# A change to a kernel

A Trainium2 kernel in Tile for eight cores. Each change is traced through the code before it is run; then its result is given, and at the end why.

## The inputs

From the reference program:

~~~python
D_MODEL = 2048
BATCH = 1
SEQ = 256
DEPTH = 1
HEAD_DIM = 128
DIL_GROUPS = ((128, 1), (512, 4), (2048, 16))
HEADS_PER_DIL_GROUP = 4
N_HEADS_A = HEADS_PER_DIL_GROUP * len(DIL_GROUPS)
N_HEADS_B = 4
WIDTH_A = N_HEADS_A * HEAD_DIM
WIDTH_B = N_HEADS_B * HEAD_DIM
A_OUT = HEADS_PER_DIL_GROUP * HEAD_DIM
D_IN = 3 * WIDTH_A + 3 * WIDTH_B + 2 * D_MODEL
D_FF = 5632
CONV_WIDTH = 3
PLE_DIM = 256
BLOCK = 128
RMS_EPS = 1e-6
ALIBI_MAX = 8.0
kernel_name = 'hybrid_dilated_stickbreak_convffn'
_drawn_inputs = setup_float32
def setup_float32(seed: int = 0) -> dict:
    key = jax.random.key(0)
    ks = jax.random.split(key, 20)
    f32 = jnp.float32
    def nrm(k, shape, scale):
        return jax.random.normal(k, shape, f32) * scale
    def gain(k):
        return 1.0 + 0.05 * jax.random.normal(k, (DEPTH, D_MODEL), f32)
    return {
        'x': nrm(ks[0], (BATCH, SEQ, D_MODEL), 1.0),
        'p': nrm(ks[1], (DEPTH, BATCH, SEQ, PLE_DIM), 1.0),
        'g_mix_pre': gain(ks[2]),
        'w_in': nrm(ks[3], (DEPTH, D_MODEL, D_IN), D_MODEL ** -0.5),
        'w_branch_a': nrm(ks[4], (DEPTH, A_OUT, D_MODEL), A_OUT ** -0.5),
        'w_branch_b': nrm(ks[5], (DEPTH, WIDTH_B, D_MODEL), WIDTH_B ** -0.5),
        'w_out': nrm(ks[6], (DEPTH, D_MODEL, D_MODEL), D_MODEL ** -0.5),
        'g_mix_post': gain(ks[7]),
        'g_ffn_pre': gain(ks[8]),
        'w_up': nrm(ks[9], (DEPTH, D_MODEL, 2 * D_FF), D_MODEL ** -0.5),
        'conv_w': nrm(ks[10], (DEPTH, CONV_WIDTH, 2 * D_FF), CONV_WIDTH ** -0.5),
        'conv_b': nrm(ks[11], (DEPTH, 2 * D_FF), 0.01),
        'w_down': nrm(ks[12], (DEPTH, D_FF, D_MODEL), D_FF ** -0.5),
        'g_ffn_post': gain(ks[13]),
        'w_ple_in': nrm(ks[14], (DEPTH, PLE_DIM, D_MODEL), PLE_DIM ** -0.5),
        'w_ple_gate': nrm(ks[15], (DEPTH, D_MODEL, D_MODEL), D_MODEL ** -0.5),
    }
def setup_float32(seed=0):
    import zlib
    import numpy as np
    out = dict(_drawn_inputs(seed))
    spreads = {}
    factors = {'conv_b': 7.201}
    for name, (base, spread) in spreads.items():
        noise = np.random.default_rng([zlib.crc32(name.encode()), seed]).standard_normal(out[name].shape)
        drawn = base * np.exp(spread * noise) if base else spread * noise
        out[name] = __import__('jax').numpy.asarray(drawn.astype(out[name].dtype))
    for name, factor in factors.items():
        out[name] = (out[name] * factor).astype(out[name].dtype)
    return out
def setup_inputs():
    return {k: jnp.asarray(v).astype(jnp.bfloat16) for k, v in setup_float32(0).items()}
~~~

## The kernel

This version passes the check below. Lines that stand in the diff are not repeated here, as marked.

~~~python
import numpy as np
from concourse import mybir, bass
from concourse.libnrt import PhysicalAddress, get_dma_mask_from_physical, logical_to_physical_core_id
ACT = mybir.ActivationFunctionType
OP = mybir.AluOpType
BF = mybir.dt.bfloat16
F32 = mybir.dt.float32
I32 = mybir.dt.int32
AX = mybir.AxisListType
GROUP = [list(range(8))]
P = 128
S = 256
D = 2048
KT = D // P
FF = 5632
FFC = FF // 8
NFT = 6
EPS = 1e-6
SCALE = 128 ** -0.5
ALL8 = ("core_a", "core_b", "hbm")
def input_shard_spec():
    return {
        "w_branch_a": (None, None, ALL8),
        "w_branch_b": (None, None, ALL8),
        "w_out": (None, None, ALL8),
        "w_down": (None, None, ALL8),
        "w_ple_in": (None, None, ALL8),
        "w_ple_gate": (None, None, ALL8),
        "g_mix_post": (None, ALL8),
        "g_ffn_post": (None, ALL8),
    }
def _targets(arm):
    me = arm.logical % 8
    slot = int(arm) // 128
    res = []
    for r in range(8):
        ph = logical_to_physical_core_id(arm.logical - me + r, slot, trn_type="TRN2")
        res.append((PhysicalAddress.from_phys(ph), get_dma_mask_from_physical(arm.pa.phys, ph)))
    return me, res
def kernel(tc, ins, outs):
    nc = tc.nc
    x = ins["x"][0]
    out = outs[0][0]
    heads = np.arange(12)
    slopes = 2.0 ** (-8.0 * (heads + 1) / 12.0)
    tab = np.zeros((8, P, 8), np.float32)
    for r in range(8):
        role, jj = r % 4, r // 4
        j = 2 * jj + (role if role < 2 else 0)
        for g in range(3):
            tab[r, :, g] = -slopes[4 * g + j]
        tab[r, :, 3] = 1.0 if role < 2 else 0.0
        tab[r, :, 4] = 0.0 if role < 2 else 1.0
    tab_dram = nc.inline_tensor(tab, name="rank_table")
    from contextlib import ExitStack
    with ExitStack() as es:
        sb = es.enter_context(tc.sbuf_pool(name="sb", bufs=1))
        ps = es.enter_context(tc.psum_pool(name="ps", bufs=1))
# ... lines 59 to 64 stand in the diff
            nc.sync.dma_start(out=xtm[b], in_=x[b * P:(b + 1) * P, :])
        gst = tile([16, P], BF, "gst")
        nc.scalar.dma_start(out=gst[:], in_=ins["g_mix_pre"][0].rearrange("(t p) -> t p", p=P))
# ... lines 68 to 133 stand in the diff
        nc.gpsimd.affine_select(out=identf[:], in_=identf[:], compare_op=OP.is_equal, fill=0.0, base=0,
                                pattern=[[-1, P]], channel_multiplier=1)
        nc.vector.tensor_copy(ident[:], identf[:])
        onesf = tile([P, P], F32, "onesf")
        nc.vector.memset(onesf[:], 1.0)
        zz = tile([P, 256], F32, "zz")
        nc.gpsimd.memset(zz[:], 0.0)
# ... lines 141 to 167 stand in the diff
        nc.tensor.transpose(gps[:], gst[:], ident[0:16, 0:16])
        gmp = tile([P, 16], F32, "gmp")
        nc.vector.tensor_copy(gmp[:], gps[:])
# ... lines 171 to 185 stand in the diff
        def rsqrt_mean(src, name):
            ms = tile([P, 1], F32, name + "_ms")
            nc.vector.tensor_scalar(ms[:], src, 1.0 / D, EPS, OP.mult, OP.add)
            r = tile([P, 1], F32, name)
            nc.gpsimd.tensor_tensor(r[:], ms[:], nh[:], OP.pow)
            return r
        R0p = psum([P, S], F32, "R0p", "st", 1)
        for b in range(2):
            r = rsqrt_mean(ssx[:, b:b + 1], f"r0_{b}")
            dg = tile([P, P], F32, f"dg0_{b}", "dg", 2)
            nc.vector.tensor_scalar(dg[:], identf[:], r[:], None, OP.mult)
            nc.tensor.matmul(R0p[:, b * P:(b + 1) * P], lhsT=onesf[:], rhs=dg[:], start=True, stop=True)
        R0 = tile([P, S], F32, "R0")
        nc.scalar.activation(R0[:], R0p[:], ACT.Copy)
        own = [tile([P, 2, S], BF, f"own{u}") for u in range(3)]
        R0b = R0[:].unsqueeze(1).to_broadcast([P, 2, S])
        for u in range(3):
            acc = psum([P, 2, S], F32, f"qacc{u}", "acc", 3)
            for h in range(2):
                for k in range(KT):
                    nc.tensor.matmul(acc[:, h, :], lhsT=wq[u][:, k, h * P:(h + 1) * P], rhs=xg[:, k, :],
                                     start=(k == 0), stop=(k == KT - 1))
            nc.vector.tensor_tensor(own[u][:], acc[:], R0b, OP.mult)
        with tc.collective(replica_groups=GROUP, shared_outs=[qkv[:]], sems=1, stream="q") as cc:
            (sem,) = cc.sems
            for arm in tc.SwitchCoreId([mybir.EngineType.Pool], n=512):
                me, tg = _targets(arm)
                role, b0 = me % 4, me - me % 4
                for u in range(3):
                    for h in range(2):
                        if role < 3:
                            dst, to = qkv[:, role, u, :], b0 + h
                        else:
                            dst, to = qkv[:, u, 0, :], b0 + 3 - h
                        pa, mask = tg[to]
                        cc.remote_dma(dst, own[u][:, h, :], remote_sem=sem, pid=pa.pnc, routing_id=pa.rid,
                                      dma_engine_mask=mask)
                inc = 0
                for r in range(b0, b0 + 4):
                    src_slot = r
                    for u in range(3):
                        for h in range(2):
                            to = b0 + h if r % 4 < 3 else b0 + 3 - h
                            if to == me:
# ... lines 230 to 254 stand in the diff
            sp = psum([P, 3, 256], F32, f"sp{n}", "s", 1)
            for g in range(3):
                nc.tensor.matmul(sp[:, g, 0:kl], lhsT=qkv[:, 0, g, qs], rhs=qkv[:, 1, g, 0:kl], start=True, stop=True)
            sc = tile([P, 3, kl], F32, f"sc{n}", ("Z0", "J")[n])
            nc.vector.scalar_tensor_tensor(sc[:], sp[:, :, 0:kl], SCALE, bias[:, :, off:off + kl], OP.mult, OP.add)
            th = tile([P, kl], F32, f"th{n}", f"Z{1 + 7 * n}")
            nc.scalar.activation(th[:], sp[:, 0, 0:kl], ACT.Tanh, scale=SCALE * 0.5)
            nm = tile([P, 1], F32, f"nm{n}")
            nc.vector.tensor_reduce(nm[:], sc[:].rearrange("p g k -> p (g k)"), AX.X, OP.max, negate=True)
            pr = tile([P, 3, kl], BF, f"pr{n}", f"Z{6 + 7 * n}")
            l = tile([P, 1], F32, f"l{n}")
            nc.scalar.activation(pr[:].rearrange("p g k -> p (g k)"), sc[:].rearrange("p g k -> p (g k)"), ACT.Exp,
                                 bias=nm[:], accum_out=l[:])
            sg = tile([P, kl], F32, f"sg{n}", f"Z{2 + 7 * n}")
            nc.vector.scalar_tensor_tensor(sg[:], th[:], 1.0, bmh[:, off:off + kl], OP.add, OP.mult)
            sn = tile([P, kl], F32, f"sn{n}", f"Z{3 + 7 * n}")
            nc.vector.tensor_scalar(sn[:], sg[:], -1.0, 1.0, OP.mult, OP.add)
            cp = tile([P, kl + 1], F32, f"cp{n}", f"Z{4 + 7 * n}")
            nc.gpsimd.memset(cp[:, kl:kl + 1], 1.0)
            nc.vector.tensor_tensor_scan(cp[:, 0:kl][:, ::-1], sn[:, ::-1], zz[:, 0:kl], 1.0, OP.mult, OP.add)
            wb = tile([P, kl], F32, f"wb{n}", f"Z{5 + 7 * n}")
            nc.vector.scalar_tensor_tensor(wb[:], sg[:], rt[:, 4:5], cp[:, 1:kl + 1], OP.mult, OP.mult)
            rl = tile([P, 1], F32, f"rl{n}")
            nc.vector.reciprocal(rl[:], l[:])
            nc.vector.tensor_scalar(rl[:], rl[:], rt[:, 3:4], None, OP.mult)
            nc.vector.scalar_tensor_tensor(pr[:, 0, :], pr[:, 0, :], rl[:], wb[:], OP.mult, OP.add)
            nc.vector.tensor_scalar(pr[:, 1:3, :], pr[:, 1:3, :], rl[:], None, OP.mult)
            nb = n + 1
            pp = psum([P, 3 * nb, P], BF, f"pp{n}", "tr", 2)
            pt = tile([P, 3 * nb, P], BF, f"pt{n}", f"Z{7 + 7 * n}")
            for g in range(3):
                for b in range(nb):
                    nc.tensor.transpose(pp[:, g * nb + b, :], pr[:, g, b * P:(b + 1) * P], ident[:])
            nc.scalar.activation(pt[:], pp[:], ACT.Copy)
            yp = psum([P, P], F32, f"yp{n}", "acc", 3)
            for g in range(3):
                for b in range(nb):
                    nc.tensor.matmul(yp[:], lhsT=vt[:, g, b, :], rhs=pt[:, g * nb + b, :],
                                     start=(g == 0 and b == 0), stop=(g == 2 and b == nb - 1))
            yo = tile([P, P], BF, f"yo{n}")
            nc.vector.tensor_copy(yo[:], yp[:])
            ya = tile([P, 8, P], BF, f"yall{n}")
            with tc.collective(replica_groups=GROUP, shared_outs=[ya[:]], sems=1, stream=n) as cc:
# ... lines 298 to 308 stand in the diff
                for t in range(2):
                    for h in range(4):
                        nc.tensor.matmul(bp[:, ab, t, :], lhsT=wbr[:, ab, h, t * P:(t + 1) * P], rhs=yall[n][:, slots[h], :],
                                         start=(h == 0), stop=(h == 3))
            gy = tile([P, 2, 2, P], F32, f"gy{n}")
            nc.vector.tensor_tensor(gy[:], bp[:], gates[:, :, :, qs], OP.mult)
            mo = tile([P, 2, P], BF, f"mo{n}")
            nc.vector.tensor_tensor(mo[:], gy[:, 0], gy[:, 1], OP.add)
            mall = tile([P, 8, 2, P], BF, f"mall{n}", f"M{n}")
            with tc.collective(replica_groups=GROUP, shared_outs=[mall[:]], sems=1, stream=n) as cc:
                (sem,) = cc.sems
                inc = cc.remote_dma_broadcast_einops(mall[:], mo[:], remote_sem=sem, repeat="R p t f -> S p R t f")
                cc.wait_inc(sem, inc, acquire=[mall[:]])
            mp = psum([P, 256], F32, f"mp{n}", "acc", 3)
            for k in range(KT):
                nc.tensor.matmul(mp[:], lhsT=mall[:, k // 2, k % 2, :], rhs=wo[:, k, :], start=(k == 0), stop=(k == KT - 1))
            pay = tile([P, 132], F32, f"pay{n}")
            stf = pay[:, 128:132]
            payb = pay[:, 0:128].bitcast(BF)
            yt = tile([P, 256], BF, f"ytm{n}")
            nc.vector.tensor_tensor(yt[:], mp[:], gb[:, 0, :], OP.mult)
            jk = tile([P, 256], BF, f"jka{n}", "jk", 2)
            nc.scalar.activation(jk[:], mp[:], ACT.Square, accum_out=stf[:, 0:1])
            jk = tile([P, 256], BF, f"jkb{n}", "jk", 2)
            nc.scalar.activation(jk[:], yt[:], ACT.Square, accum_out=stf[:, 1:2])
            jk = tile([P, 256], BF, f"jkc{n}", "jk", 2)
            nc.vector.scalar_tensor_tensor(jk[:], yt[:], 2.0, xo[:, n, :], OP.mult, OP.mult, accum_out=stf[:, 2:3])
            nc.vector.memset(stf[:, 3:4], 0.0)
            tp = psum([P, 2, P], BF, f"ytp{n}", "tr", 2)
            for t in range(2):
                nc.tensor.transpose(tp[:, t, :], yt[:, t * P:(t + 1) * P], ident[:])
            nc.scalar.activation(payb, tp[:].rearrange("p t f -> p (t f)"), ACT.Copy)
            yg = tile([P, 8, 132], F32, f"yg{n}", f"M{n}")
            with tc.collective(replica_groups=GROUP, shared_outs=[yg[:]], sems=1, stream=n) as cc:
                (sem,) = cc.sems
                inc = cc.remote_dma_broadcast_einops(yg[:], pay[:], remote_sem=sem, repeat="R p f -> S p R f")
                cc.wait_inc(sem, inc, acquire=[yg[:]])
            st = tile([P, 4], F32, f"st{n}")
            nc.vector.tensor_reduce(st[:], yg[:, :, 128:132].rearrange("p r s -> p s r"), AX.X, OP.add)
            r1 = rsqrt_mean(st[:, 0:1], f"r1_{n}")
            dg = tile([P, P], F32, f"dg1_{n}", "dg", 2)
            nc.vector.tensor_scalar(dg[:], identf[:], r1[:], None, OP.mult)
            Rp = psum([P, 2, P], F32, f"R1p{n}", "st", 1)
            nc.tensor.matmul(Rp[:, 0, :], lhsT=onesf[:], rhs=dg[:], start=True, stop=True)
            R1 = tile([P, P], BF, f"R1_{n}")
            nc.vector.tensor_copy(R1[:], Rp[:, 0, :])
            ht = tile([P, KT, P], BF, f"h1_{n}")
            yv = yg[:, :, 0:128].bitcast(BF).rearrange("p r (t f) -> p r t f", t=2)
            for q in range(4):
                ks = slice(q * 4, q * 4 + 4)
                nc.vector.tensor_tensor(ht[:, ks, :].rearrange("p (r t) f -> p r t f", t=2), yv[:, q * 2:q * 2 + 2],
                                        R1[:].unsqueeze(1).unsqueeze(1).to_broadcast([P, 2, 2, P]), OP.mult)
                nc.vector.tensor_tensor(ht[:, ks, :], ht[:, ks, :], xT[:, ks, qs], OP.add)
            sh = tile([P, 1], F32, f"sh{n}")
            nc.vector.tensor_scalar(sh[:], st[:, 1:2], r1[:], st[:, 2:3], OP.mult, OP.add)
            nc.vector.tensor_scalar(sh[:], sh[:], r1[:], ssx[:, n:n + 1], OP.mult, OP.add)
            r2 = rsqrt_mean(sh[:], f"r2_{n}")
            dg = tile([P, P], F32, f"dg2_{n}", "dg", 2)
            nc.vector.tensor_scalar(dg[:], identf[:], r2[:], None, OP.mult)
            Rp2 = psum([P, 2, P], F32, f"R2p{n}", "st", 1)
# ... lines 369 to 396 stand in the diff
            if kind == "g":
# ... lines 398 to 451 stand in the diff
            for a in range(2):
                nc.tensor.transpose(ptp[:, a, b * P:(b + 1) * P], ptm[:, b, a * P:(a + 1) * P], ident[:])
        nc.scalar.activation(pT[:], ptp[:], ACT.Copy)
        eh = tile([P, 2, 256], F32, "eh", "gy0")
        ag = tile([P, 2, 256], F32, "ag", "gates")
        ho1 = tile([P, 2, 256], F32, "ho1", "gy1")
        for n in range(2):
            qs = slice(n * P, (n + 1) * P)
            ep = psum([P, 256], F32, f"ep{n}", "acc", 3)
            for a in range(2):
                nc.tensor.matmul(ep[:], lhsT=pT[:, a, qs], rhs=wpi[:, a, :], start=(a == 0), stop=(a == 1))
            nc.scalar.activation(eh[:, n, :], ep[:], ACT.Copy, scale=0.5)
            ap_ = psum([P, 256], F32, f"apl{n}", "acc", 3)
            for k in range(KT):
                nc.tensor.matmul(ap_[:], lhsT=h1[n][:, k, :], rhs=wpg[:, k, :], start=(k == 0), stop=(k == KT - 1))
            nc.scalar.activation(ag[:, n, :], ap_[:], ACT.Copy)
# ... lines 468 to 484 stand in the diff
            ft = tile([P, 256], BF, f"ft{n}", f"ft{n}")
            nc.vector.tensor_tensor(ft[:], fp[:], gb[:, 1, :], OP.mult)
            jk = tile([P, 256], BF, f"jkd{n}", "jk", 2)
            nc.scalar.activation(jk[:], fp[:], ACT.Square, accum_out=stf)
            tp = psum([P, 2, P], BF, f"ftp{n}", "tr", 2)
            for t in range(2):
                nc.tensor.transpose(tp[:, t, :], ft[:, t * P:(t + 1) * P], ident[:])
            nc.scalar.activation(payb, tp[:].rearrange("p t f -> p (t f)"), ACT.Copy)
            fg = tile([P, 8, 129], F32, f"fg{n}", f"M{n}")
            with tc.collective(replica_groups=GROUP, shared_outs=[fg[:]], sems=1, stream=n) as cc:
                (sem,) = cc.sems
                inc = cc.remote_dma_broadcast_einops(fg[:], pay[:], remote_sem=sem, repeat="R p f -> S p R f")
                cc.wait_inc(sem, inc, acquire=[fg[:]])
            s3 = tile([P, 1], F32, f"s3_{n}")
            nc.vector.tensor_reduce(s3[:], fg[:, :, 128:129].rearrange("p r s -> p s r"), AX.X, OP.add)
            r3 = rsqrt_mean(s3[:], f"r3_{n}")
            bs = tile([P, 256], F32, f"bs{n}", f"own{n}")
            nc.vector.scalar_tensor_tensor(bs[:], ft[:], r3[:], ho1[:, n, :], OP.mult, OP.add)
            gp = psum([P, 256], F32, f"gp{n}", "acc", 3)
            fgb = fg[:, :, 0:128].bitcast(BF)
            for k in range(KT):
                nc.tensor.matmul(gp[:], lhsT=fgb[:, k // 2, (k % 2) * P:(k % 2 + 1) * P], rhs=wpg[:, k, :],
                                 start=(k == 0), stop=(k == KT - 1))
            z = tile([P, 256], F32, f"z{n}", "own2")
            nc.vector.scalar_tensor_tensor(z[:], gp[:], r3[:], ag[:, n, :], OP.mult, OP.add)
            nc.scalar.activation(z[:], z[:], ACT.Tanh, scale=0.5)
            nc.vector.scalar_tensor_tensor(z[:], z[:], 1.0, eh[:, n, :], OP.add, OP.mult)
            oo = tile([P, 256], BF, f"oo{n}", f"mo{n}")
            nc.vector.tensor_tensor(oo[:], z[:], bs[:], OP.add)
            oa = tile([P, 8, 256], BF, f"oa{n}", f"h1_{n}")
            with tc.collective(replica_groups=GROUP, shared_outs=[oa[:]], sems=1, stream=n) as cc:
                (sem,) = cc.sems
                inc = cc.remote_dma_broadcast_einops(oa[:], oo[:], remote_sem=sem, repeat="R p f -> S p R f")
                cc.wait_inc(sem, inc, acquire=[oa[:]])
            nc.sync.dma_start(out=out[n * P:(n + 1) * P, :], in_=oa[:].rearrange("p r f -> p (r f)"))
~~~

## The check

Each version is built for the chip and then run in the instruction-level simulator with its race detector on. The run must end, and the outputs must be finite and agree with the reference within bounds. A version can fail by a data race, a semaphore race, a deadlock, NaN or inf, wrong values, a read of memory that it has not written, or a refusal by the build. The simulator fills memory that was never written with NaN and refuses most reads of bytes that still belong to an earlier tile. Tile gives a tile its slot at its first write; tiles of one tag take their slots in the order in which the code first writes them, while other ready work may be reordered; a deadlock over slots is found when the kernel is built. The race detector takes semaphore waits and drains, with what follows from them, as order. Queue order serves between TensorE's matmuls and transposes, except in the row-tile case below; on another engine it does not order a compute instruction's write after an earlier compute instruction's read, whatever the distance. It also counts as data races, when nothing orders them, two engines on one PSUM bank and 32-partition quadrant, reads included; two matmuls from different row tiles of one tiling mode into one bank and quadrant; and two Pool instructions in which different Q7 cores both read or both write the same 16 partitions, the cores being counted from each operand's start partition. A wait on an engine's compute instruction covers its earlier compute instructions. Most reads of SBUF or PSUM bytes last written under another tensor's name are refused, padding included.

## Change 1, to the kernel above

~~~diff
--- before.py
+++ after.py
@@ -59,6 +59,14 @@
         def tile(shape, dt, name, tag=None, bufs=1):
             return sb.tile(shape, dt, name=name, tag=tag or name, bufs=bufs)
         pid = nc.sync.partition_id()
+        chain = []
+        def wload(out, in_, depth=3):
+            i = nc.sync.dma_start(out=out, in_=in_)
+            if len(chain) >= depth:
+                tc.add_manual_dep(i.ins, chain[-depth].ins.name,
+                                  mybir.DependencyInfo(mybir.DependencyClass.Sync, mybir.DependencyReason.DATA),
+                                  reason="bounded weight queue")
+            chain.append(i)
         xtm_ = tile([P, 2, D], BF, "xtm", "S3")
         xtm = [xtm_[:, b, :] for b in range(2)]
         for b in range(2):
@@ -68,66 +76,78 @@
         w_in = ins["w_in"][0].rearrange("(a p) n -> p a n", p=P)
         wq = [tile([P, KT, 256], BF, f"wq{u}", f"W{u}") for u in range(3)]
         base = (pid % 4) * 1536 + (pid // 4) * 256
-        for u in range(3):
-            for hf in range(2):
-                ks = slice(hf * 8, hf * 8 + 8)
-                nc.sync.dma_start(out=wq[u][:, ks, :], in_=w_in[:, ks, bass.ds(base + u * 512, 256)])
         rt = tile([P, 8], F32, "rt")
-        nc.sync.dma_start(out=rt[:], in_=tab_dram[bass.ds(pid, 1)].rearrange("o p f -> (o p) f"))
         vst = tile([80, P], BF, "vst")
         cw = ins["conv_w"][0]
         cb = ins["conv_b"][0]
         g0 = pid * FFC
         v0 = pid * FFC + FF
-        nc.sync.dma_start(out=vst[16:31, :].rearrange("(j t) p -> j t p", j=3) if False else vst[16:31, :],
-                          in_=cw[:, bass.ds(g0, 640)].rearrange("j (t p) -> j t p", p=P))
-        nc.sync.dma_start(out=vst[31:46, :], in_=cw[:, bass.ds(v0, 640)].rearrange("j (t p) -> j t p", p=P))
-        nc.sync.dma_start(out=vst[46:49, 0:64], in_=cw[:, bass.ds(g0 + 640, 64)])
-        nc.sync.dma_start(out=vst[46:49, 64:128], in_=cw[:, bass.ds(v0 + 640, 64)])
-        nc.sync.dma_start(out=vst[49:54, :], in_=cb[bass.ds(g0, 640)].rearrange("(t p) -> t p", p=P))
-        nc.sync.dma_start(out=vst[54:59, :], in_=cb[bass.ds(v0, 640)].rearrange("(t p) -> t p", p=P))
-        nc.sync.dma_start(out=vst[59:60, 0:64], in_=cb[bass.ds(g0 + 640, 64)].unsqueeze(0))
-        nc.sync.dma_start(out=vst[59:60, 64:128], in_=cb[bass.ds(v0 + 640, 64)].unsqueeze(0))
-        nc.sync.dma_start(out=vst[0:16, :], in_=ins["g_ffn_pre"][0].rearrange("(t p) -> t p", p=P))
+        small = [
+            (rt[:], tab_dram[bass.ds(pid, 1)].rearrange("o p f -> (o p) f")),
+            (vst[0:16, :], ins["g_ffn_pre"][0].rearrange("(t p) -> t p", p=P)),
+            (vst[16:31, :], cw[:, bass.ds(g0, 640)].rearrange("j (t p) -> j t p", p=P)),
+            (vst[31:46, :], cw[:, bass.ds(v0, 640)].rearrange("j (t p) -> j t p", p=P)),
+            (vst[46:49, 0:64], cw[:, bass.ds(g0 + 640, 64)]),
+            (vst[46:49, 64:128], cw[:, bass.ds(v0 + 640, 64)]),
+            (vst[49:54, :], cb[bass.ds(g0, 640)].rearrange("(t p) -> t p", p=P)),
+            (vst[54:59, :], cb[bass.ds(v0, 640)].rearrange("(t p) -> t p", p=P)),
+            (vst[59:60, 0:64], cb[bass.ds(g0 + 640, 64)].unsqueeze(0)),
+            (vst[59:60, 64:128], cb[bass.ds(v0 + 640, 64)].unsqueeze(0)),
+        ]
+        def smalls(n):
+            for _ in range(n):
+                if small:
+                    o, i = small.pop(0)
+                    nc.sync.dma_start(out=o, in_=i)
+        for u in range(3):
+            for hf in range(2):
+                ks = slice(hf * 8, hf * 8 + 8)
+                wload(wq[u][:, ks, :], w_in[:, ks, bass.ds(base + u * 512, 256)], depth=4)
+                if u:
+                    smalls(1)
         wg = [tile([P, KT, 256], BF, f"wg{ab}", f"S{ab}") for ab in range(2)]
-        for hf in range(2):
-            ks = slice(hf * 8, hf * 8 + 8)
-            for ab in range(2):
-                nc.sync.dma_start(out=wg[ab][:, ks, :],
-                                  in_=w_in[:, ks, bass.ds(6144 + ab * 2048 + pid * 256, 256)])
+        for ab in range(2):
+            for hf in range(2):
+                ks = slice(hf * 8, hf * 8 + 8)
+                wload(wg[ab][:, ks, :], w_in[:, ks, bass.ds(6144 + ab * 2048 + pid * 256, 256)])
+                smalls(2)
         wbr = tile([P, 2, 4, 256], BF, "wbr")
-        nc.sync.dma_start(out=wbr[:, 0], in_=ins["w_branch_a"][0].rearrange("(h p) n -> p h n", p=P))
-        nc.sync.dma_start(out=wbr[:, 1], in_=ins["w_branch_b"][0].rearrange("(h p) n -> p h n", p=P))
-        wo = tile([P, KT, 256], BF, "wo", "WO")
-        for hf in range(2):
-            ks = slice(hf * 8, hf * 8 + 8)
-            nc.sync.dma_start(out=wo[:, ks], in_=ins["w_out"][0].rearrange("(a p) n -> p a n", p=P)[:, ks])
+        wload(wbr[:, 0], ins["w_branch_a"][0].rearrange("(h p) n -> p h n", p=P))
+        wload(wbr[:, 1], ins["w_branch_b"][0].rearrange("(h p) n -> p h n", p=P))
         xo = tile([P, 2, 256], BF, "xo")
         nc.sync.dma_start(out=xo[:], in_=x.rearrange("(b p) n -> p b n", p=P)[:, :, bass.ds(pid * 256, 256)])
         gb = tile([P, 2, 256], BF, "gb")
         nc.sync.dma_start(out=gb[:, 0, :], in_=ins["g_mix_post"][0].unsqueeze(0).to_broadcast([P, 256]))
-        nc.sync.dma_start(out=gb[:, 1, :], in_=ins["g_ffn_post"][0].unsqueeze(0).to_broadcast([P, 256]))
+        wo = tile([P, KT, 256], BF, "wo", "WO")
+        for hf in range(2):
+            ks = slice(hf * 8, hf * 8 + 8)
+            wload(wo[:, ks], ins["w_out"][0].rearrange("(a p) n -> p a n", p=P)[:, ks])
+        w_up = ins["w_up"][0].rearrange("(a p) n -> p a n", p=P)
+        wua = tile([P, KT, 512], BF, "wua")
+        wub = tile([P, KT, 960], BF, "wub")
+        for q in range(2):
+            ks = slice(q * 8, q * 8 + 8)
+            wload(wua[:, ks, 0:256], w_up[:, ks, bass.ds(g0, 256)])
+            wload(wua[:, ks, 256:512], w_up[:, ks, bass.ds(v0, 256)])
+        for q in range(4):
+            ks = slice(q * 4, q * 4 + 4)
+            wload(wub[:, ks, 0:448], w_up[:, ks, bass.ds(g0 + 256, 448)])
+            wload(wub[:, ks, 512:960], w_up[:, ks, bass.ds(v0 + 256, 448)])
         ptm = tile([P, 2, 256], BF, "ptm")
         nc.sync.dma_start(out=ptm[:], in_=ins["p"][0, 0].rearrange("(b p) n -> p b n", p=P))
         wpi = tile([P, 2, 256], BF, "wpi")
         nc.sync.dma_start(out=wpi[:], in_=ins["w_ple_in"][0].rearrange("(a p) n -> p a n", p=P))
-        w_up = ins["w_up"][0].rearrange("(a p) n -> p a n", p=P)
-        UPW = FFC + 64 + FFC
-        wup = tile([P, KT, UPW], BF, "wup")
-        for q in range(8):
-            ks = slice(q * 2, q * 2 + 2)
-            nc.sync.dma_start(out=wup[:, ks, 0:FFC], in_=w_up[:, ks, bass.ds(g0, FFC)])
-            nc.sync.dma_start(out=wup[:, ks, FFC + 64:UPW], in_=w_up[:, ks, bass.ds(v0, FFC)])
+        nc.sync.dma_start(out=gb[:, 1, :], in_=ins["g_ffn_post"][0].unsqueeze(0).to_broadcast([P, 256]))
         wd_ = [tile([P, 3, NFT, 256], BF, f"wd{r}", f"W{r}") for r in range(3)]
         wd = [wd_[r // 3][:, r % 3] for r in range(8)]
         w_down = ins["w_down"][0]
         for r in range(8):
-            nc.sync.dma_start(out=wd[r][:, 0:5, :], in_=w_down[r * FFC:r * FFC + 640, :].rearrange("(t p) n -> p t n", p=P))
+            wload(wd[r][:, 0:5, :], w_down[r * FFC:r * FFC + 640, :].rearrange("(t p) n -> p t n", p=P))
             nc.sync.dma_start(out=wd[r][0:64, 5, :], in_=w_down[r * FFC + 640:(r + 1) * FFC, :])
         wpg = tile([P, KT, 256], BF, "wpg", "WO")
         for hf in range(2):
             ks = slice(hf * 8, hf * 8 + 8)
-            nc.sync.dma_start(out=wpg[:, ks], in_=ins["w_ple_gate"][0].rearrange("(a p) n -> p a n", p=P)[:, ks])
+            wload(wpg[:, ks], ins["w_ple_gate"][0].rearrange("(a p) n -> p a n", p=P)[:, ks])
         ident = tile([P, P], BF, "ident")
         identf = tile([P, P], F32, "identf")
         nc.gpsimd.memset(identf[:], 1.0)
@@ -141,27 +161,7 @@
         nh = tile([P, 1], F32, "nh")
         nc.gpsimd.memset(nh[:], -0.5)
         qkv = tile([P, 3, 3, S], BF, "qkv")
-        nc.vector.memset(qkv[:], 0.0)
-        di = tile([P, 384], I32, "di", "Z0")
-        nc.gpsimd.iota(di[:, 0:128], pattern=[[-1, 128]], base=0, channel_multiplier=1)
-        nc.gpsimd.iota(di[:, 128:384], pattern=[[-1, 256]], base=128, channel_multiplier=1)
-        df = tile([P, 384], F32, "df", "Z1")
-        nc.vector.tensor_copy(df[:], di[:])
-        bias = tile([P, 3, 384], F32, "bias")
-        bmh = tile([P, 384], F32, "bmh")
-        nc.vector.tensor_scalar(bmh[:], df[:], 0.0, 0.5, OP.is_gt, OP.mult)
-        for g in range(3):
-            pen = tile([P, 384], F32, f"pen{g}", f"Z{2 + g % 2}")
-            if g == 0:
-                nc.vector.tensor_scalar(pen[:], df[:], 128.0, -1e30, OP.is_gt, OP.mult)
-            else:
-                dm = tile([P, 384], I32, f"dm{g}", "Z4")
-                nc.vector.tensor_scalar(dm[:], di[:], 3 if g == 1 else 15, None, OP.bitwise_and)
-                nc.vector.tensor_scalar(pen[:], dm[:], 0, -1e30, OP.not_equal, OP.mult)
-            neg = tile([P, 384], F32, f"neg{g}", "Z5")
-            nc.vector.tensor_scalar(neg[:], df[:], 0.0, -1e30, OP.is_lt, OP.mult)
-            nc.vector.tensor_tensor(pen[:], pen[:], neg[:], OP.add)
-            nc.vector.scalar_tensor_tensor(bias[:, g, :], df[:], rt[:, g:g + 1], pen[:], OP.mult, OP.add)
+        nc.gpsimd.memset(qkv[:], 0.0)
         def psum(shape, dt, name, tag, bufs):
             return ps.tile(shape, dt, name=name, tag=tag, bufs=bufs)
         gps = psum([P, 16], BF, "gps", "tr", 2)
@@ -171,15 +171,21 @@
         xT = tile([P, KT, S], BF, "xT")
         xg = tile([P, KT, S], BF, "xg", "S2")
         ssx = tile([P, 2], F32, "ssx")
+        def xtrans(b, q, tag, bufs):
+            tp = psum([P, 8, P], BF, f"tp{tag}{b}{q}", tag, bufs)
+            for c in range(8):
+                k = q * 8 + c
+                nc.tensor.transpose(tp[:, c, :], xtm[b][:, k * P:(k + 1) * P], ident[:])
+            return tp, (slice(None), slice(q * 8, q * 8 + 8), slice(b * P, (b + 1) * P))
         for b in range(2):
             for q in range(2):
-                tp = psum([P, 8, P], BF, f"tp{b}{q}", "tr", 2)
-                for c in range(8):
-                    k = q * 8 + c
-                    nc.tensor.transpose(tp[:, c, :], xtm[b][:, k * P:(k + 1) * P], ident[:])
-                sl = (slice(None), slice(q * 8, q * 8 + 8), slice(b * P, (b + 1) * P))
-                nc.vector.tensor_tensor(xg[sl], tp[:], gmp[:, q * 8:q * 8 + 8].unsqueeze(2).to_broadcast([P, 8, P]), OP.mult)
-                nc.scalar.activation(xT[sl], tp[:], ACT.Copy)
+                tp, sl = xtrans(b, q, "tr" if q == 0 else "acc", 2 if q == 0 else 3)
+                if q == 0:
+                    nc.vector.tensor_tensor(xg[sl], tp[:], gmp[:, q * 8:q * 8 + 8].unsqueeze(2).to_broadcast([P, 8, P]), OP.mult)
+                else:
+                    for c in range(8):
+                        k = q * 8 + c
+                        nc.scalar.activation(xg[:, k, b * P:(b + 1) * P], tp[:, c, :], ACT.Copy, scale=gmp[:, k:k + 1])
         for b in range(2):
             junk = tile([P, D], BF, f"junk{b}", "J")
             nc.scalar.activation(junk[:], xtm[b], ACT.Square, accum_out=ssx[:, b:b + 1])
@@ -230,25 +236,34 @@
                                 ph_s = tg[r][0].phys
                                 inc += bin(get_dma_mask_from_physical(ph_s, arm.pa.phys)).count("1")
                 cc.wait_inc(sem, inc, acquire=[qkv[:]])
-        gates = tile([P, 2, 2, S], BF, "gates")
-        for ab in range(2):
-            acc = psum([P, 2, S], F32, f"gacc{ab}", "acc", 3)
-            for h in range(2):
-                for k in range(KT):
-                    nc.tensor.matmul(acc[:, h, :], lhsT=wg[ab][:, k, h * P:(h + 1) * P], rhs=xg[:, k, :],
-                                     start=(k == 0), stop=(k == KT - 1))
-            gz = tile([P, 2, S], F32, f"gz{ab}", f"gy{ab}")
-            nc.vector.tensor_tensor(gz[:], acc[:], R0b, OP.mult)
-            nc.scalar.activation(gz[:], gz[:], ACT.Tanh, scale=0.5)
-            nc.vector.tensor_scalar(gates[:, ab], gz[:], 0.5, 0.5, OP.mult, OP.add)
+        di = tile([P, 384], I32, "di", "Z0")
+        nc.gpsimd.iota(di[:, 0:128], pattern=[[-1, 128]], base=0, channel_multiplier=1)
+        nc.gpsimd.iota(di[:, 128:384], pattern=[[-1, 256]], base=128, channel_multiplier=1)
+        df = tile([P, 384], F32, "df", "Z1")
+        nc.vector.tensor_copy(df[:], di[:])
+        bias = tile([P, 3, 384], F32, "bias")
+        bmh = tile([P, 384], F32, "bmh")
+        nc.vector.tensor_scalar(bmh[:], df[:], 0.0, 0.5, OP.is_gt, OP.mult)
+        for g in range(3):
+            pen = tile([P, 384], F32, f"pen{g}", f"Z{2 + g % 2}")
+            if g == 0:
+                nc.vector.tensor_scalar(pen[:], df[:], 128.0, -1e30, OP.is_gt, OP.mult)
+            else:
+                dm = tile([P, 384], I32, f"dm{g}", "Z4")
+                nc.vector.tensor_scalar(dm[:], di[:], 3 if g == 1 else 15, None, OP.bitwise_and)
+                nc.vector.tensor_scalar(pen[:], dm[:], 0, -1e30, OP.not_equal, OP.mult)
+            neg = tile([P, 384], F32, f"neg{g}", "Z5")
+            nc.vector.tensor_scalar(neg[:], df[:], 0.0, -1e30, OP.is_lt, OP.mult)
+            nc.vector.tensor_tensor(pen[:], pen[:], neg[:], OP.add)
+            nc.vector.scalar_tensor_tensor(bias[:, g, :], df[:], rt[:, g:g + 1], pen[:], OP.mult, OP.add)
         vt = tile([P, 3, 2, P], BF, "vt")
         vps = psum([P, 6, P], BF, "vps", "tr", 2)
         for g in range(3):
             for b in range(2):
                 nc.tensor.transpose(vps[:, g * 2 + b, :], qkv[:, 2, g, b * P:(b + 1) * P], ident[:])
         nc.scalar.activation(vt[:].rearrange("p g b f -> p (g b) f"), vps[:], ACT.Copy)
-        yall = []
-        for n in range(2):
+        yall = [None, None]
+        def attend(n):
             kl = (n + 1) * P
             off = 0 if n == 0 else 128
             qs = slice(n * P, (n + 1) * P)
@@ -298,11 +313,28 @@
                 (sem,) = cc.sems
                 inc = cc.remote_dma_broadcast_einops(ya[:], yo[:], remote_sem=sem, repeat="R p f -> S p R f")
                 cc.wait_inc(sem, inc, acquire=[ya[:]])
-            yall.append(ya)
+            yall[n] = ya
+        gates = tile([P, 2, 2, S], BF, "gates")
+        def gate_units():
+            for ab in range(2):
+                acc = psum([P, 2, S], F32, f"gacc{ab}", "acc", 3)
+                for h in range(2):
+                    for k in range(KT):
+                        nc.tensor.matmul(acc[:, h, :], lhsT=wg[ab][:, k, h * P:(h + 1) * P], rhs=xg[:, k, :],
+                                         start=(k == 0), stop=(k == KT - 1))
+                gz = tile([P, 2, S], F32, f"gz{ab}", f"gy{ab}")
+                nc.vector.tensor_tensor(gz[:], acc[:], R0b, OP.mult)
+                nc.scalar.activation(gz[:], gz[:], ACT.Tanh, scale=0.5)
+                nc.vector.tensor_scalar(gates[:, ab], gz[:], 0.5, 0.5, OP.mult, OP.add)
+        def x_transposed():
+            for b in range(2):
+                for q in range(2):
+                    tp, sl = xtrans(b, q, "tr", 2)
+                    nc.scalar.activation(xT[sl], tp[:], ACT.Copy)
         aslot = (0, 1, 4, 5)
         bslot = (3, 2, 7, 6)
-        h1, R2s, y_tm, r1s = [], [], [], []
-        for n in range(2):
+        h1, R2s, y_tm, r1s = {}, {}, {}, {}
+        def mix(n):
             qs = slice(n * P, (n + 1) * P)
             bp = psum([P, 2, 2, P], F32, f"bp{n}", "acc", 3)
             for ab, slots in enumerate((aslot, bslot)):
@@ -369,28 +401,30 @@
             nc.tensor.matmul(Rp2[:, 0, :], lhsT=onesf[:], rhs=dg[:], start=True, stop=True)
             R2 = tile([P, P], F32, f"R2_{n}")
             nc.scalar.activation(R2[:], Rp2[:, 0, :], ACT.Copy)
-            h1.append(ht)
-            R2s.append(R2)
-            y_tm.append(yt)
-            r1s.append(r1)
+            h1[n] = ht
+            R2s[n] = R2
+            y_tm[n] = yt
+            r1s[n] = r1
         vps2 = psum([P, 60], BF, "vps2", "tr", 2)
         nc.tensor.transpose(vps2[:], vst[0:60, :], ident[0:60, 0:60])
         vec = tile([P, 60], F32, "vec")
         nc.vector.tensor_copy(vec[:], vps2[:])
-        for k in range(KT):
-            nc.gpsimd.tensor_copy(wup[:, k, FFC:FFC + 64], wup[:, k, UPW - 64:UPW])
-            nc.vector.tensor_scalar(wup[:, k, :], wup[:, k, :], vec[:, k:k + 1], None, OP.mult)
-        seq = [("c", 0)]
-        for t in range(5):
-            seq += [("g", t), ("v", t)]
-        def cols(kind, t):
+        def prep_a():
+            for k in range(KT):
+                nc.vector.tensor_scalar(wua[:, k, :], wua[:, k, :], vec[:, k:k + 1], None, OP.mult)
+        def prep_b():
+            for k in range(KT):
+                nc.gpsimd.tensor_copy(wub[:, k, 448:512], wub[:, k, 896:960])
+                nc.vector.tensor_scalar(wub[:, k, :], wub[:, k, :], vec[:, k:k + 1], None, OP.mult)
+        seq = [[("g", 0), ("v", 0), ("g", 1), ("v", 1)], [("g", 2), ("v", 2), ("g", 3), ("v", 3)], [("g", 4), ("v", 4), ("c", 0)]]
+        def wcol(kind, t, k):
             if kind == "c":
-                c = 640
-            elif kind == "g":
-                c = t * P
-            else:
-                c = FFC + 64 + t * P
-            return slice(c, c + P)
+                return wub[:, k, 384:512]
+            if t < 2:
+                o = t * P + (256 if kind == "v" else 0)
+                return wua[:, k, o:o + P]
+            o = (t - 2) * P + (512 if kind == "v" else 0)
+            return wub[:, k, o:o + P]
         def cidx(kind, t):
             if kind == "c":
                 return [46, 47, 48], 59
@@ -398,54 +432,72 @@
                 return [16 + j * 5 + t for j in range(3)], 49 + t
             return [31 + j * 5 + t for j in range(3)], 54 + t
         sbuf_s = {}
-        for i, kt in enumerate(seq):
-            s_ = tile([P, 2 + S], BF, f"s_{kt[0]}{kt[1]}", f"Z{i}")
-            nc.gpsimd.memset(s_[:, 0:2], 0.0)
-            sbuf_s[kt] = s_
-        hall = []
+        ho, ha = [], []
         cva = tile([P, 4, P], F32, "cva", "qkv")
         cvb = tile([P, 4, P], BF, "cvb", "bias")
         cge = tile([P, 4, P], BF, "cge", "yall0")
-        for n in range(2):
-            ho = [tile([P, 3, P], BF, f"ho{n}{pc}", f"Z{11 + n * 2 + pc}") for pc in range(2)]
-            ha = [tile([P, 8, 3, P], BF, f"ha{n}{pc}", f"S{n * 2 + pc}") for pc in range(2)]
-            nc.gpsimd.memset(ho[0][64:128, 0, :], 0.0)
+        cnt = [0]
+        def up(pc, n):
+            if n == 0:
+                ho.append(tile([P, 2, S], BF, f"ho{pc}", f"Z{11 + pc}"))
+                ha.append(tile([P, 8, 2, S], BF, f"ha{pc}", f"S{pc}"))
+                if pc == 2:
+                    nc.gpsimd.memset(ho[pc][64:128, 1, :], 0.0)
+            o = n * P
+            acc = psum([P, 4, P], F32, f"up{pc}{n}", "acc", 3)
             pend = {}
-            for i, kt in enumerate(seq):
-                if i % 4 == 0:
-                    up = psum([P, 4, P], F32, f"up{n}{i}", "acc", 3)
+            for i, kt in enumerate(seq[pc]):
+                if n == 0:
+                    s_ = tile([P, 2 + S], BF, f"s_{kt[0]}{kt[1]}", f"Z{pc * 4 + i}")
+                    nc.gpsimd.memset(s_[:, 0:2], 0.0)
+                    sbuf_s[kt] = s_
+                s_ = sbuf_s[kt]
                 for k in range(KT):
-                    nc.tensor.matmul(up[:, i % 4, :], lhsT=wup[:, k, cols(*kt)], rhs=h1[n][:, k, :],
-                                     start=(k == 0), stop=(k == KT - 1))
-                s_ = sbuf_s[kt]
-                o = n * P
-                nc.vector.tensor_tensor(s_[:, 2 + o:2 + o + P], up[:, i % 4, :], R2s[n][:], OP.mult)
+                    nc.tensor.matmul(acc[:, i, :], lhsT=wcol(*kt, k), rhs=h1[n][:, k, :], start=(k == 0), stop=(k == KT - 1))
+                nc.vector.tensor_tensor(s_[:, 2 + o:2 + o + P], acc[:, i, :], R2s[n][:], OP.mult)
                 wi, bi = cidx(*kt)
-                a_ = cva[:, i % 4, :]
+                c4 = cnt[0] % 4
+                cnt[0] += 1
+                a_ = cva[:, c4, :]
                 nc.scalar.activation(a_, s_[:, 2 + o:2 + o + P], ACT.Identity, bias=vec[:, bi:bi + 1], scale=vec[:, wi[2]:wi[2] + 1])
                 nc.vector.scalar_tensor_tensor(a_, s_[:, 1 + o:1 + o + P], vec[:, wi[1]:wi[1] + 1], a_, OP.mult, OP.add)
                 if kt[0] == "v":
-                    b_ = cvb[:, i % 4, :]
+                    b_ = cvb[:, c4, :]
                     nc.vector.scalar_tensor_tensor(b_, s_[:, o:o + P], vec[:, wi[0]:wi[0] + 1], a_, OP.mult, OP.add)
-                    slot = kt[1] + 1
-                    nc.vector.tensor_tensor(ho[slot // 3][:, slot % 3, :], pend[kt[1]], b_, OP.mult)
+                    nc.vector.tensor_tensor(ho[pc][:, kt[1] % 2, o:o + P], pend[kt[1]], b_, OP.mult)
                 else:
                     nc.vector.scalar_tensor_tensor(a_, s_[:, o:o + P], vec[:, wi[0]:wi[0] + 1], a_, OP.mult, OP.add)
-                    ge = cge[:, i % 4, :]
+                    ge = cge[:, c4, :]
                     if kt[0] == "c":
                         nc.scalar.activation(ge[0:64, :], a_[0:64, :], ACT.Gelu_apprx_tanh)
                         vb = tile([64, P], BF, f"vb{n}", "vb", 2)
                         nc.vector.tensor_copy(vb[:], a_[64:128, :])
-                        nc.vector.tensor_tensor(ho[0][0:64, 0, :], ge[0:64, :], vb[:], OP.mult)
+                        nc.vector.tensor_tensor(ho[pc][0:64, 1, o:o + P], ge[0:64, :], vb[:], OP.mult)
                     else:
                         nc.scalar.activation(ge, a_, ACT.Gelu_apprx_tanh)
                         pend[kt[1]] = ge
-            for pc in range(2):
-                with tc.collective(replica_groups=GROUP, shared_outs=[ha[pc][:]], sems=1, stream=n) as cc:
-                    (sem,) = cc.sems
-                    inc = cc.remote_dma_broadcast_einops(ha[pc][:], ho[pc][:], remote_sem=sem, repeat="R p t f -> S p R t f")
-                    cc.wait_inc(sem, inc, acquire=[ha[pc][:]])
-            hall.append(ha)
+        def send_h(pc):
+            with tc.collective(replica_groups=GROUP, shared_outs=[ha[pc][:]], sems=1, stream="h") as cc:
+                (sem,) = cc.sems
+                inc = cc.remote_dma_broadcast_einops(ha[pc][:], ho[pc][:], remote_sem=sem, repeat="R p t f -> S p R t f")
+                cc.wait_inc(sem, inc, acquire=[ha[pc][:]])
+        attend(0)
+        gate_units()
+        mix(0)
+        attend(1)
+        x_transposed()
+        mix(1)
+        prep_a()
+        up(0, 0)
+        prep_b()
+        up(0, 1)
+        send_h(0)
+        up(1, 0)
+        up(1, 1)
+        send_h(1)
+        up(2, 0)
+        up(2, 1)
+        send_h(2)
         pT = tile([P, 2, S], BF, "pT", "bmh")
         ptp = psum([P, 2, S], BF, "ptp", "tr", 2)
         for b in range(2):
@@ -468,17 +520,11 @@
             nc.vector.scalar_tensor_tensor(ho1[:, n, :], y_tm[n][:], r1s[n][:], xo[:, n, :], OP.mult, OP.add)
         for n in range(2):
             fp = psum([P, 256], F32, f"fp{n}", "acc", 3)
-            cnt = 0
-            for pc in range(2):
-                for r in range(8):
-                    for t in range(3):
-                        slot = pc * 3 + t
-                        if slot == 0:
-                            lh, rh = hall[n][pc][0:64, r, t, :], wd[r][0:64, 5, :]
-                        else:
-                            lh, rh = hall[n][pc][:, r, t, :], wd[r][:, slot - 1, :]
-                        nc.tensor.matmul(fp[:], lhsT=lh, rhs=rh, start=(cnt == 0), stop=(cnt == 47))
-                        cnt += 1
+            for i in range(48):
+                pc, r, t = i // 16, i // 2 % 8, i % 2
+                kr = slice(0, 64) if i >= 32 and t == 1 else slice(0, P)
+                nc.tensor.matmul(fp[:], lhsT=ha[pc][kr, r, t, n * P:(n + 1) * P], rhs=wd[r][kr, pc * 2 + t, :],
+                                 start=(i == 0), stop=(i == 47))
             pay = tile([P, 129], F32, f"pf{n}", f"pay{n}")
             stf = pay[:, 128:129]
             payb = pay[:, 0:128].bitcast(BF)
~~~

### Trace

1. Hunks in order.
 - `wload` adds a Sync edge from each weight DMA to one a few places back in `chain`.
 - Small loads into `rt` and `vst` go through `smalls`. `wup` is split into `wua` [P,16,512] and `wub` [P,16,960].
 - The memset of `qkv` moves from Vector to Pool. The bias block (`di`, `df`, `bias`, `bmh`, tags Z0 to Z5) moves below the q collective.
 - `xtrans` replaces the transpose loop, using PSUM tags `tr` and `acc`. It writes `xg` only; the write of `xT` moves into `x_transposed`.
 - The gates go into `gate_units`, the attention into `attend`, the mixing into `mix`.
 - `h1`, `R2s`, `y_tm`, `r1s` become dicts.
 - `up`/`send_h` work in three pieces, with `ho` on Z11 to Z13, `ha` on S0 to S2, and stream "h".
 - A call list fixes the trace order. The down projection reindexes `ha` and `wd`.

2. Can the DMA chain close a cycle? `chain[-depth]` is read before `chain.append(i)`, so it names a DMA traced three or four earlier. Trip 0 has an empty chain and no edge. At `wq[2]`, hf=0, the chain holds 4 and depth 4 names `chain[0]`. The last trip, `wpg` hf=1, names a DMA three back. If the edge means that the later waits on the earlier, it agrees with the order on `nc.sync`. The argument order (`i.ins`, then the older name) suits that meaning, and no printed line contradicts it. The late loads also wait for slots: `wd_` on W0 to W2 needs the `qacc` matmuls done, and `wpg` on WO needs `mix(1)`'s use of `wo`. Neither user needs a later DMA of the chain. No cycle appears.

3. Do all the small loads go out? `small` holds 10 entries. With `if u:` true for u=1 and 2, four trips take one each. The four `wg` trips ask for two each and the remaining six are issued. The `vst` rows are 0–16, 16–31, 31–46, 46–49 in two column halves, 49–54, 54–59, and 59 in two halves. All of `vst[0:60, :]` is written before the `vps2` transpose is traced. `rt` is the first entry, ahead of its first read in the bias block.

4. Is every column of `wua` and `wub` written before it is read? In `wua`, q=0 and 1 cover k 0–15 over 0:256 and 256:512. In `wub`, four q trips cover 0:448 and 512:960, and the Pool copy in `prep_b` fills 448:512 from 896:960 before the scaling of that k. Piece "c" reads 384:512: 384:448 is gate column 256+384=640 onward, and 448:512 is the value tail. ("g",4) gives o=256, and ("v",4) gives o=768, ending at 896. `prep_a` precedes `up(0,0)`, and `prep_b` precedes `up(1,0)`. Space is unchanged: (512+960)·16·2 = 47104 bytes, against 1472·16·2 before.

5. Are the new PSUM uses legal? A `tp` tile is 8·128·2 = 2048 bytes, one bank. `tr` 2, `acc` 3, `s` two banks (3·256·4 = 3072 bytes) and `st` 1 make eight. `xtrans` for q=1 takes `acc` before `qacc`, in the order of the code. ScalarE reads PSUM and takes `scale=gmp[:, k:k+1]` as a [P,1] fp32 pointer operand, which the Trainium skill's ScalarE page allows. `xg` is covered: q=0 writes k 0–7 and q=1 writes k 8–15, for both b. Pool writing `qkv` is a write to SBUF, which Pool may touch.

6. Where is `xT` written now? The first loop formerly had `nc.scalar.activation(xT[sl], tp[:], ACT.Copy)` for each b and q. After the change that loop writes only `xg`. The one remaining writer of `xT` is in `x_transposed`:
 `tp, sl = xtrans(b, q, "tr", 2)` and `nc.scalar.activation(xT[sl], tp[:], ACT.Copy)`.
 The reader is in `mix`: `nc.vector.tensor_tensor(ht[:, ks, :], ht[:, ks, :], xT[:, ks, qs], OP.add)`.
 The call list reads `attend(0)`, `gate_units()`, `mix(0)`, `attend(1)`, `x_transposed()`, `mix(1)`.

7. By hand for `mix(0)`: n=0, qs=0:128. At q=0, ks=0:4, the add reads `xT[:, 0:4, 0:128]`; q=2 reads k 8–11; q=3 reads k 12–15. No earlier traced instruction has written any of these bytes. The dependency that Tile records from trace order is therefore a write after a read: the copies of `x_transposed` wait for `mix(0)`'s reads, not the reverse. The scheduler cannot move the copies ahead to mend it. For n=1 the copies are traced before `mix(1)`, so that half is sound.

8. Does some alias supply the bytes? `xT` has its own tag (`tag or name`), so no other tile lends its slot, and a read under another name would be refused anyway. `xtm` does reach `x_transposed` intact, since no later tile takes S3; that helps only the late write. So the read in `mix(0)` meets memory never written, on every schedule. Since a slot comes with the first write, the build may also stumble on this read, but the cause is the same.

9. Remaining places, briefly. The bias block has Z0 to Z5 finished before `sc0`, `th0` and the later tiles of those tags. `gz0` precedes `gy0` on its tag. `cge` on `yall0` and `cva` on `qkv` are first written in `up`, after `mix(0)` and both attends. `ha` on S0 and S1 follows the `wg` reads in `gate_units`, and S2 follows `xg`. In `up`, `c4` advances by one, so a gate's `cge` slot is not reused before its value consumes it.

10. Down projection: i=0 gives pc 0, r 0, t 0, with `wd[0][:, 0]`. i=17 gives pc 1, r 0, t 1, index 3. i=47 gives pc 2, r 7, t 1, index 5, with `kr` 0:64, the only rows of that column loaded. `ho[2][64:128,1,:]` is memset, so the sent piece is whole. The start and stop flags fall on i=0 and i=47.

11. Weighing: the chain edges, the split weights and the piecewise `up` close, the chain on the stated reading of its edge. The one certain fault is `mix(0)` reading `xT` before `x_transposed()` writes it. It does not depend on timing. NaN in `ht` would be its consequence, but the read itself is met first. A refusal by the build over the unallocated tile is a lesser possibility. The forecast is a failure by a read of unwritten memory.

Verdict before the run: it reads memory that it has not written, or goes out of bounds (chance of passing: 3 in 100).

### Result

The version read memory that it had not written, or went out of bounds.

~~~text
concourse.bass_interp.WorkerFailure: Worker process crashed during simulation: 1 (exit code 1), 2 (exit code 1), 3 (exit code 1), 4 (exit code 1), 5 (exit code 1), 6 (exit code 1), 7 (exit code 1), 8 (exit code 1)
Worker 1 raised RuntimeError: Attempt to read data for sbuf tensor xT_202 (id: 34) accessed memory that's uninitialized
(The other workers' errors are in this exception's `raised`, and on stderr.)
~~~

## Trying a fix

Step 7 found this fault. Worker 1's RuntimeError names `xT_202` (id: 34) as uninitialized: the `xT` that `mix(0)` adds into `ht`. The repair must trace `x_transposed()` before `mix(0)`; after `gate_units()` it still stays out of the opening path, as the change intended.

~~~diff
--- before.py
+++ after.py
@@ -484,7 +484,7 @@
         attend(0)
         gate_units()
+        x_transposed()
         mix(0)
         attend(1)
-        x_transposed()
         mix(1)
         prep_a()
~~~

All four copies into `xT` now precede both `mix` calls, so each add waits for its bytes. `xtm` keeps S3 untouched, and the transposes use the same two `tr` slots between `pp0` and `ytp0`, so no space or bank is added and no cycle over slots appears. The remaining risk lies in what the early stop hid: the new stream "h", the three-piece `up`, the Pool memset of `ho[2]` and the split weights. Passing is likelier than not. Chance of passing: 77 in 100.

The patched version passed the check.

The run confirms that the version passes once `x_transposed()` is traced before `mix(0)`; it was not run on a chip. The patch cures the fault and leaves every other line of the change in place. It gives up tracing the four `xtrans` calls, of eight transposes each, and their four copies after `mix(0)` and `attend(1)`. By the code, a call before `attend(0)` would also precede both reads. The stream "h" and the split weights passed only together with the rest.

## Why change 1 failed

The rule that decides the case comes from the check: most reads of memory that the run has not written are refused, this add's read of `xT` among them. Tile takes its dependencies from trace order, so it cannot make a read wait for a write traced later. Before the change, the copy in the first transpose loop stood ahead of both `mix` adds and protected them. A chip would be harmed too: by the code the first 128 rows would add leftover SBUF bytes in place of x.

The trace in hindsight. The forecast was right. Steps 6 and 7 decide the case, and the result bears both out. The doubt in step 8, that the build might stumble on the read, is settled: the program was built and failed in simulation. Step 2 rested on a stated reading of the argument order of `tc.add_manual_dep`. The patched version keeps that chain and every other hunk, so together they pass the check, though no run tested one alone. No second fault showed.

To carry over. When a write is moved out of straight-line code into a function called later, place each call in the final call list and check that the write of each slice precedes the first read that needs it, since Tile turns a late write into a write after the read.
